# A change to a kernel

A Trainium2 kernel in Tile. Each change is traced through the code before it is run; then its result is given, and at the end why.

## The inputs

From the reference program:

~~~python
D_MODEL = 1024
BATCH = 1
SEQ = 512
DEPTH = 1
DEC_BATCH = 8
DEC_SEQ = 8
PAST_LEN = 4096
PAGE_SIZE = 128
MIX_WIDTH = 2 * D_MODEL
SSD_WIDTH = MIX_WIDTH // 2
RWKV_WIDTH = MIX_WIDTH - SSD_WIDTH
SSD_HEAD_DIM = 64
SSD_HEADS = SSD_WIDTH // SSD_HEAD_DIM
SSD_GROUPS = 2
SSD_HPG = SSD_HEADS // SSD_GROUPS
SSD_STATE = 128
SSD_CONV = 4
SSD_CHUNK = 128
SSD_CONV_DIM = SSD_WIDTH + 2 * SSD_GROUPS * SSD_STATE
RWKV_HEAD_DIM = 64
RWKV_HEADS = RWKV_WIDTH // RWKV_HEAD_DIM
DECAY_LORA = 64
AAA_LORA = 64
GATE_LORA = 128
RWKV_PROJ = 3 * RWKV_WIDTH + DECAY_LORA + AAA_LORA + GATE_LORA
IN_PROJ = SSD_WIDTH + SSD_CONV_DIM + SSD_HEADS + RWKV_PROJ
IN_SPLITS = (SSD_WIDTH, SSD_WIDTH + SSD_CONV_DIM, SSD_WIDTH + SSD_CONV_DIM + SSD_HEADS)
XBC_SPLITS = (SSD_WIDTH, SSD_WIDTH + SSD_GROUPS * SSD_STATE)
RWKV_SPLITS = (RWKV_WIDTH, 2 * RWKV_WIDTH, 3 * RWKV_WIDTH, 3 * RWKV_WIDTH + DECAY_LORA,
               3 * RWKV_WIDTH + DECAY_LORA + AAA_LORA)
PLE_DIM = 256
~~~

The reference program's inputs, by name, type and shape:

~~~text
x_prompt: float32 [1, 512, 1024]
x_sample: float32 [8, 8, 1024]
state_ssm: float32 [1, 8, 16, 64, 128]
state_conv: float32 [1, 8, 3, 1536]
state_wkv: float32 [1, 8, 16, 64, 64]
state_shift: float32 [1, 8, 1, 3328]
p_prompt: float32 [1, 1, 512, 256]
p_sample: float32 [1, 8, 8, 256]
norm_mix: float32 [1, 1024]
w_in: float32 [1, 1024, 5904]
conv_w: float32 [1, 4, 1536]
conv_b: float32 [1, 1536]
dt_bias: float32 [1, 16]
a_log: float32 [1, 16]
d_skip: float32 [1, 16]
ssd_norm: float32 [1, 1024]
shift_mu: float32 [1, 3328]
w0: float32 [1, 1024]
w2: float32 [1, 64, 1024]
a0: float32 [1, 1024]
a2: float32 [1, 64, 1024]
g2: float32 [1, 128, 1024]
k_k: float32 [1, 1024]
k_a: float32 [1, 1024]
r_k: float32 [1, 1024]
ln_x_w: float32 [1, 1024]
ln_x_b: float32 [1, 1024]
w_out: float32 [1, 2048, 1024]
norm_ffn: float32 [1, 1024]
w_gate: float32 [1, 1024, 2816]
w_up: float32 [1, 1024, 2816]
w_down: float32 [1, 2816, 1024]
norm_ple: float32 [1, 1024]
w_ple_gate: float32 [1, 1024, 1024]
w_ple_proj: float32 [1, 256, 1024]
norm_final: float32 [1024]
~~~

## The kernel

This version passes the check below. Parts that the changes do not touch are left out, as marked.

~~~python
import math
from contextlib import ExitStack
import concourse.bass as bass
import concourse.tile as tile
from concourse import mybir
from concourse.masks import make_identity
F32 = mybir.dt.float32
F32R = mybir.dt.float32r
AF = mybir.ActivationFunctionType
ALU = mybir.AluOpType
AX = mybir.AxisListType
PSUM = bass.MemoryType.PSUM
DRAM = bass.MemoryType.DRAM
P = 128
D = 1024
NT = 576
ND = 64
HALF = 288
KT = D // P
NFF = 22
C_DECAY = math.exp(-0.5)
EPS = 1e-6
GN_EPS = 64e-5
PV = {}
_at = 0
for _name, _n in (
    ("norm_mix", 8), ("shift_mu", 26), ("w0", 8), ("a0", 8), ("k_k", 8), ("k_a", 8), ("r_k", 8),
    ("ln_x_w", 8), ("ln_x_b", 8), ("conv_w", 48), ("conv_b", 12), ("d_skip", 8), ("ssd_norm", 8),
    ("norm_ffn", 8), ("norm_ple", 8), ("norm_final", 8),
# ... lines 30 to 32 left out
PV_COLS = _at
NSLOT = 10
SLOT = 603
RW_LORA, RW_GATE = 24, 25
G0AT = 5
NHELD = 1
PLE = 0
ZF = (2, 2, 1, 1)
FILL = (5, 4, 4, 4)
FP = ((1, 0, 1, 0, 1, 0, 0, 0), (1, 0, 1, 0, 1, 0, 0, 0), (1, 0, 1, 0, 1, 0, 0, 0), (1, 0, 0, 0, 1, 0, 0, 3))
def in_tiles(q):
    return [8 + 2 * q, 9 + 2 * q, 2 * q, 2 * q + 1, 16 + 2 * q, 17 + 2 * q]
CONV_BC = [8, 9, 10, 11]
CONV_X = [0, 1, 2, 3, 4, 5, 6, 7]
def projections():
    rest = [("xbc", c) for c in CONV_BC] + [("dt", 0)] + [("xbc", c) for c in CONV_X] + [("z", c) for c in range(8)]
    out = []
    for q in range(4):
        out += [(q, c) for c in in_tiles(q)]
        out += rest[:FILL[q]]
        rest = rest[FILL[q]:]
    return out + rest
def hybrid_step(ctx, tc, A):
    nc = tc.nc
    V, S, G, T = nc.vector, nc.scalar, nc.gpsimd, nc.tensor
    dbg = A.get("dbg")
    mark = A.get("mark", lambda s: None)
    cp = ctx.enter_context(tc.tile_pool(name="cp", bufs=1))
    wp = ctx.enter_context(tc.tile_pool(name="wp", bufs=2))
    xp = ctx.enter_context(tc.tile_pool(name="xp", bufs=8))
    lin = ctx.enter_context(tc.tile_pool(name="lin", bufs=2, space=PSUM))
    dp = ctx.enter_context(tc.tile_pool(name="dp", bufs=1, space=DRAM))
    uid = [0]
    def nm(s):
        uid[0] += 1
        return f"{s}_{uid[0]}"
    def act(out, in_, func=AF.Copy, scale=1.0, bias=0.0):
        S.activation(out, in_, func, bias=bias, scale=scale)
    lins, turn = [lin], [0]
    def lin_bank():
        turn[0] += 1
        return lins[turn[0] // 2 % len(lins)].tile([P, 1024], F32, tag="lin", name=nm("lin"))
    def lin_ps(off=224):
        return lin_bank()[:, off:off + NT]
    def bank(pool, tag, bufs):
        return pool.tile([P, 512], F32, tag=tag, name=nm(tag), bufs=bufs)
    HV = ((0, HALF), (HALF, NT))
    WIN = ((0, 0, 128), (1, 128, 128), (2, 256, 128), (3, 384, 128), (4, 448, 128))
    def const(name, shape, dt=F32):
        return cp.tile(shape, dt, tag=name, name=name)
# ... lines 83 to 88 left out
    V.tensor_scalar(nega[:], nega[:], -1.0, None, ALU.mult)
    def par(name, i=0):
        at, _ = PV[name]
        return pv[:, at + i:at + i + 1]
# ... lines 93 to 106 left out
    def keep(out, pattern, base, cm, op=ALU.is_ge):
        G.affine_select(out=out, in_=out, pattern=pattern, compare_op=op, fill=0.0, base=base,
                        channel_multiplier=cm)
# ... lines 110 to 126 left out
    at, _ = PV["w0"]
    V.tensor_scalar(hw[:, 0:16], pv[:, at:at + 16], 0.5, None, ALU.mult)
    at, _ = PV["conv_w"]
    V.tensor_scalar(hw[:, 16:76], pv[:, at:at + 60], 0.5, None, ALU.mult)
    omu = const("omu", [P, 26])
    at, n = PV["shift_mu"]
    V.tensor_scalar(omu[:], pv[:, at:at + n], -1.0, 1.0, ALU.mult, ALU.add)
    hka = const("hka", [P, 16])
    at, n = PV["k_a"]
# ... lines 136 to 139 left out
    def split(src, pool, tags, shape, lo_eng=None, hi=None, lo=None, **kw):
        hi = hi if hi is not None else pool.tile(shape, F32R, tag=tags[0], name=nm(tags[0]), **kw)
        lo = lo if lo is not None else pool.tile(shape, F32R, tag=tags[1], name=nm(tags[1]), **kw)
        act(hi[:], src)
        flip[0] += 1
        eng = lo_eng or (G if flip[0] % 2 else V)
        eng.tensor_tensor(lo[:], src, hi[:].bitcast(F32), ALU.subtract)
        return hi, lo
    def wsplit(src, n, hi=None, lo=None):
        raw = wp.tile([P, 512], F32, tag="raw", name=nm("raw"), bufs=3)
        nc.sync.dma_start(raw[:, 0:n], src)
        if hi is None:
            hi = wp.tile([P, 512], F32R, tag="whi", name=nm("whi"))
            lo = wp.tile([P, 512], F32R, tag="wlo", name=nm("wlo"))
        act(hi[:, 0:n], raw[:, 0:n])
        flip[0] += 1
        eng = G if flip[0] % 2 else V
        eng.tensor_tensor(lo[:, 0:n], raw[:, 0:n], hi[:, 0:n].bitcast(F32), ALU.subtract)
        return hi, lo
    ahead = []
    def wload(nk, hi=None, lo=None):
        if ahead:
            return ahead.pop(0)
        n = nk * P
        src = A["wts"][wat[0]:wat[0] + P * n].rearrange("(p n) -> p n", p=P)
        wat[0] += P * n
        return wsplit(src, n, hi, lo)
    def mm3(ps, whi, wlo, xhi, xlo, first, last, halves=None):
        for a, b in halves or HV:
            T.matmul(ps[:, a:b], whi, xhi[:, a:b], start=first, stop=False)
            T.matmul(ps[:, a:b], whi, xlo[:, a:b], start=False, stop=False)
            T.matmul(ps[:, a:b], wlo, xhi[:, a:b], start=False, stop=last)
    def linear(xs, ps):
        nk = len(xs)
        for k in range(0, nk, 4):
            b = min(4, nk - k)
            hi, lo = wload(b)
            for i in range(b):
                xh, xl = xs[k + i]
                mm3(ps, hi[:, i * P:(i + 1) * P], lo[:, i * P:(i + 1) * P], xh, xl, k + i == 0, k + i == nk - 1)
    def fsum(ps, w, x):
        for a, b in HV:
            T.matmul(ps[:, a:b], w, x[:, a:b], start=True, stop=True)
    mix = ExitStack()
    sp = mix.enter_context(tc.tile_pool(name="sp", bufs=1, side="right"))
    s2_ = ExitStack()
    s2 = s2_.enter_context(tc.tile_pool(name="s2", bufs=1, side="right"))
    early_ = ExitStack()
    se = early_.enter_context(tc.tile_pool(name="se", bufs=1))
    sq_ = mix.enter_context(tc.tile_pool(name="sq", bufs=1, space=PSUM))
    rmask = se.tile([P, NT], mybir.dt.bfloat16, tag="rmask", name="rmask")
# ... lines 191 to 193 left out
    sst = se.tile([P, 26, 9], F32, tag="sst", name="sst")
    nc.sync.dma_start(sst[:], A["s_shift"])
    sho = se.tile([P, 26, 9], F32, tag="sho", name="sho")
    def cx_ps():
        return bank(sq_, "cx", 2)
    def tr_ps():
        return bank(sq_, "tr", 1)
    def cb_ps():
        return bank(sq_, "cb", 1)
    def slot(name, shape=None, dt=F32):
        return se.tile(shape or [P, NT], dt, tag="s", name=nm(name), bufs=NSLOT)
    def cslot(name, shape=None, dt=F32):
        return sp.tile(shape or [P, NT], dt, tag="cv", name=nm(name), bufs=3)
    def dram(name, n, shape=(P, NT)):
        return [dp.tile(list(shape), F32, tag=f"{name}{j}", name=f"{name}_d{j}") for j in range(n)]
    gate_d, yr_d, pp_d, bv_d = dram("gate", 8), dram("yr", 8), dram("pp", 8), dram("bv", 8)
    xbc_d, sz_d = dram("xbc", 12), dram("sz", 8)
    dt_d = dp.tile([16, NT], F32, tag="dt", name="dt_d")
    mark('norm')
    xr = []
    for k in range(KT):
        x = slot("x")
        nc.sync.dma_start(x[:], A["xT"][k])
        xr.append(x)
        if k == 1:
            w0 = wload(4)
    ahead.append(w0)
    xu = [(se, sp)[i].tile([P, KT, NT], F32R, tag=f"G{i}", name=nm("xu")) for i in range(2)]
    XU, accs = [], [None, None]
    for k in range(KT):
        hi, lo = xu[0][:, k], xu[1][:, k]
        act(hi, xr[k][:], AF.Identity, scale=par("norm_mix", k))
        V.scalar_tensor_tensor(lo, xr[k][:], par("norm_mix", k), hi.bitcast(F32), ALU.mult, ALU.subtract)
        XU.append((hi, lo))
    for k in range(KT):
        sq = (se, sp)[k % 2].tile([P, NT], F32, tag=f"bk{k % 2}", name=nm("sq"), bufs=2)
        act(sq[:], xr[k][:], AF.Square)
        if accs[k % 2] is not None:
            (G, V)[k % 2].tensor_tensor(sq[:], sq[:], accs[k % 2][:], ALU.add)
        accs[k % 2] = sq
    V.tensor_tensor(accs[0][:], accs[0][:], accs[1][:], ALU.add)
    r0 = sp.tile([P, NT], F32, tag="gt", name=nm("rstd"), bufs=2)
    def rstd_by_token(acc, scale, a=0, b=NT, banks=None):
        t = None if banks else lin_bank()
        n = (b - a) // P
        ws = [(a + i * P, 0) for i in range(n)] + [(b - P, 64)] * ((b - a) % P // 64)
        st = banks[1][:, 96:96 + len(ws)] if banks else t[:, 600:600 + len(ws)]
        for i, (c, _) in enumerate(ws):
            T.matmul(st[:, i:i + 1], acc[:, c:c + P], ones[:, 0:1], start=True, stop=True)
        rn = cp.tile([P, 5], F32, tag="rn5", name=nm("rn5"), bufs=2)
        act(rn[:, 0:len(ws)], st, AF.Sqrt, scale=scale, bias=eps_t[:, 0:1])
        V.reciprocal(rn[:, 0:len(ws)], rn[:, 0:len(ws)])
        for i, (c, p) in enumerate(ws):
            o = c + p - a
            o = banks[o // 512][:, o % 512:o % 512 + P - p] if banks else t[:, o:o + P - p]
            T.matmul(o, rn[p:P, i:i + 1].to_broadcast([P - p, P]), ident[p:P, p:P],
                     start=True, stop=True)
        return None if banks else t[:, 0:b - a]
    def inv_rms():
        act(r0[:], rstd_by_token(accs[0], 1.0 / D))
    X = []
    def norm_x(n):
        for k in range(len(X), len(X) + n):
            V.scalar_tensor_tensor(xr[k][:], xr[k][:], par("norm_mix", k), r0[:], ALU.mult, ALU.mult)
            X.append(split(xr[k][:], xp, ("xhi", "xlo"), [P, NT]))
    def shifted(c, early=False, odd=False):
        ps = lin_ps()
        if early:
            linear(XU, ps)
            if early is not True:
                early()
            u = se.tile([P, NT], F32, tag="ar", name=nm("u"), bufs=2)
            V.tensor_tensor(u[:], ps, r0[:], ALU.mult)
            ps = u[:]
        else:
            linear(X, ps)
        t = sp.tile([P, NT], F32, tag="vo", name=nm("rw"), bufs=2) if odd else slot("rw")
        act(t[:], ps, AF.Identity, scale=omu[:, c:c + 1])
        mu = par("shift_mu", c)
        V.scalar_tensor_tensor(t[:, 0:65:8], sst[:, c, :], mu, t[:, 0:65:8], ALU.mult, ALU.add)
        V.scalar_tensor_tensor(t[:, ND + 1:NT], ps[:, ND:NT - 1], mu, t[:, ND + 1:NT], ALU.mult, ALU.add)
        t8, p8 = (a[:, 0:ND].rearrange("p (b t) -> p b t", b=8) for a in (t, ps))
        V.scalar_tensor_tensor(t8[:, :, 1:8], p8[:, :, 0:7], mu, t8[:, :, 1:8], ALU.mult, ALU.add)
        act(sho[:, c, 0:8], ps[:, 7:64:8])
        act(sho[:, c, 8:9], ps[:, NT - 1:NT])
        return t
    def conved(c):
        ps = lin_ps()
        linear(X, ps)
        cst = se.tile([P, 27], F32, tag="cst", name=nm("cst"), bufs=2)
        nc.sync.dma_start(cst[:], A["s_conv"][:, c, :])
        cso = se.tile([P, 27], F32, tag="cso", name=nm("cso"), bufs=2)
        E = cslot("E", [P, SLOT])
# ... lines 287 to 306 left out
    def zed(c):
        ps = lin_ps()
        linear(X, ps)
        h = cslot("hz")
        act(h[:], ps, AF.Copy, scale=0.5)
        th = cslot("thz")
        act(th[:], ps, AF.Tanh, scale=0.5)
        V.scalar_tensor_tensor(h[:], th[:], 1.0, h[:], ALU.add, ALU.mult)
        nc.sync.dma_start(sz_d[c][:], h[:])
    def dts():
        hi, lo = wsplit(A["wdt"], P)
        ps = lin_ps()[0:16]
# ... lines 319 to 326 left out
        V.scalar_tensor_tensor(x[:], x[:], 0.0, e[:], ALU.max, ALU.add)
        nc.sync.dma_start(dt_d[:], x[:])
    mark('lora')
    ul = shifted(RW_LORA, inv_rms)
    act(ul[0:64, :], ul[0:64, :], AF.Tanh)
    UL = split(ul[:], se, ("ulh", "ull"), [P, NT], bufs=1)
    def gate_in():
        ug = shifted(RW_GATE, True)
        act(ug[:], ug[:], AF.Tanh, scale=0.5)
        V.tensor_scalar(ug[:], ug[:], 0.5, 0.5, ALU.mult, ALU.add)
        return split(ug[:], sp, ("vo", "vo"), [P, NT], bufs=2)
    def gates(ugh):
        for h in range(2):
            gh, gl = wsplit(A["wg2"][:, h * 512:h * 512 + 512], 512)
            for jj in range(4):
                ps = lin_ps()
                mm3(ps, gh[:, jj * P:(jj + 1) * P], gl[:, jj * P:(jj + 1) * P], ugh[0], ugh[1], True, True)
                g = slot("g")
                act(g[:], ps)
                nc.sync.dma_start(gate_d[h * 4 + jj][:], g[:])
# ... lines 347 to 350 left out
    H = (slice(0, 64), slice(64, 128))
    jj2 = (0, 1)
    inverses = []
    for i in range(2):
        TT = (se, sp)[i].tile([P, 9, 2, 64], F32, tag=f"TT{i}", name=f"TT{i}")
        G.memset(TT[:], 0.0)
        inverses.append(TT)
    g9 = lambda t: t.rearrange("p (g t) -> p g t", g=9)
    class Quarter:
        pass
    todo = projections()
    Q = [Quarter() for _ in range(4)]
    for q, s in enumerate(Q):
        s.q, s.t = q, []
    def fill(n=1):
        for _ in range(min(n, len(todo))):
            which, c = todo.pop(0)
            mark(f'in{which}')
            if which == "xbc":
                conved(c)
            elif which == "z":
                zed(c)
            elif which == "dt":
                dts()
            else:
                Q[which].t.append(shifted(c, which == 0, which % 2 and len(Q[which].t) > 3))
    def fill_at(s, i):
        fill(FP[s.q][i])
    def fill_for(s):
        while len(s.t) < 6:
            fill()
        s.k, s.r, s.v = s.t[0:2], s.t[2:4], s.t[4:6]
    def token_sums(st, jj, sq):
        for w, a, n in WIN:
            T.matmul(st[:, w * 4 + jj * 2:w * 4 + jj * 2 + 2], sq[:, a:a + n], blk[:, 0:P:64], start=True, stop=True)
    def inv_norm(st, tag, scale, eps):
        rn = sp.tile([P, 20], F32, tag=tag, name=nm(tag), bufs=2)
        if eps:
            act(rn[:], st[:, 0:20], AF.Sqrt, scale=scale, bias=eps_t[:, 1:2])
        else:
            act(rn[:], st[:, 0:20], AF.Sqrt)
            V.tensor_scalar(rn[:], rn[:], 1e-12, None, ALU.max)
        V.reciprocal(rn[:], rn[:])
        return rn
    def by_channel(rn, jj, psum, tag):
        rnv = rn[:].rearrange("p (w h) -> p w h", w=5)[:, :, jj * 2:jj * 2 + 2].unsqueeze(3)
        if tag:
            rx = sp.tile([P, 5, 2, 64], F32, tag=tag, name=nm(tag), bufs=1)
            V.tensor_copy(rx[:], rnv.to_broadcast([P, 5, 2, 64]))
            rx4 = rx[:, 4]
        else:
            rx = slot("rx", [P, 4, 2, 64])
            V.tensor_copy(rx[:], rnv[:, 0:4].to_broadcast([P, 4, 2, 64]))
            rx4 = s2.tile([P, 2, 64], F32, tag="rx4", name=nm("rx4"))
            V.tensor_copy(rx4[:], rnv[:, 4].to_broadcast([P, 2, 64]))
        ps = psum()
        for w, a, n in WIN[:4]:
            T.matmul(ps[:, a:a + n], rx[:, w].rearrange("p a b -> p (a b)"), ident[:], start=True, stop=True)
        yield 0, 512, ps[:, 0:512]
        ps = psum()
        T.matmul(ps[:, 0:64], rx4[64:128].rearrange("p a b -> p (a b)"), ident[64:128, 64:128], start=True, stop=True)
        yield 512, NT, ps[:, 0:64]
    def prep(s):
        q = s.q
        mark(f'prep{q}')
        mid = q in (1, 2)
        s.AR = (se if mid else sp).tile([P, 2, 9, 64], F32, tag="ar" if mid else "arz", name=nm("ar"), bufs=1 + mid)
        s.G = (se, sp)[q % 2].tile([P, 9, 4, 128], F32, tag=f"G{q % 2}", name=nm("G"))
        s.PC = sp.tile([P, 2, 16], F32, tag="pc", name=nm("pc"), bufs=2)
        s.BK = []
        wl = wsplit(A["wl2"][:, q * 256:q * 256 + 256], 256)
        def lora(rows, jj, bias):
            ps = lin_ps()
            r = slice(rows * 64, rows * 64 + 64)
            c = slice(jj * P, jj * P + P)
            mm3(ps, wl[0][r, c], wl[1][r, c], UL[0][r, :], UL[1][r, :], True, True)
            t = slot("lo")
            act(t[:], ps, AF.Tanh, scale=0.5, bias=bias)
            return t
        st = cb_ps()
        for jj in jj2:
            j = 2 * q + jj
            sq = slot("sqk")
            act(sq[:], s.k[jj][:], AF.Square, scale=par("k_k", j))
            token_sums(st, jj, sq)
        fill_at(s, 0)
        mark(f'prep{q}')
        rn = inv_norm(st, "rn", 1.0, 0.0)
        for jj in jj2:
            j = 2 * q + jj
# ... lines 441 to 449 left out
            act(ip[:], ip[:], AF.Exp, scale=C_DECAY)
            V.tensor_tensor(s.AR[:, jj], g9(r[:]), g9(pb[:, 1:NT + 1]), ALU.mult)
            for e in range(2):
                act(s.G[H[e], :, 2 * jj + e, 64:128], s.AR[H[e], jj])
            G.tensor_copy(s.PC[:, jj, 0:8], pb[:, 8:65:8])
            G.tensor_copy(s.PC[:, jj, 8:16], pb[:, 128:NT + 1:64])
            G.memset(pb[:, 0:65:8], 1.0)
            G.memset(pb[:, 128:NT:64], 1.0)
            kk = slot("kk")
            for a0, b0, ps in by_channel(rn, jj, cb_ps, ""):
                V.scalar_tensor_tensor(kk[:, a0:b0], k[:, a0:b0], par("k_k", j), ps, ALU.mult, ALU.mult)
            bk = (se, sp)[q % 2].tile([P, 9, 2, 64], F32, tag=f"bk{q % 2}", name=nm("bk"), bufs=2)
            V.tensor_tensor(pb[:, 0:NT], kk[:], pb[:, 0:NT], ALU.mult)
            for e in range(2):
                act(s.G[H[e], :, 2 * jj + e, 0:64], g9(pb[H[e], 0:NT]))
# ... lines 465 to 467 left out
            for e in range(2):
                h = H[e]
                V.scalar_tensor_tensor(bk[h, :, e, :], g9(kk[h, :]), 0.5, g9(ip[h, :]), ALU.mult, ALU.mult)
                G.tensor_tensor(bk[h, :, 1 - e, :], g9(a[h, :]), g9(ip[h, :]), ALU.mult)
            V.scalar_tensor_tensor(r[:], r[:], par("r_k", j), a[:], ALU.mult, ALU.mult)
            fill_at(s, 2 + 2 * jj)
            mark(f'prep{q}')
# ... lines 475 to 478 left out
            nc.sync.dma_start(bv_d[j][:], t[:])
            s.BK.append(bk)
    def gram(s):
        mark(f'gram{s.q}')
        s.Lst = s2.tile([P, 9, 2, 64], F32, tag="Lst", name=nm("Lst"))
        for gs in ((0,), (1, 2), (3, 4), (5, 6), (7, 8)):
# ... lines 485 to 487 left out
            ps = lin.tile([P, 1024], F32, tag="lin", name=nm("lin"))
# ... lines 489 to 494 left out
            for e in range(2):
                pv5 = ps[:, e * 512:e * 512 + n * 256].rearrange("p (g h a t) -> p g h a t", g=n, h=2, a=2)
                V.tensor_tensor(s.Lst[H[e], gl], pv5[H[e], :, :, 0, :],
                                mk[H[e], 0].unsqueeze(1).unsqueeze(1).to_broadcast([64, n, 2, 64]), ALU.mult)
                act(s.G[H[1 - e], gl, e:4:2, 0:64], pv5[H[1 - e], :, :, 0, :])
                act(s.G[:, gl, e:4:2, 64:128], pv5[:, :, :, 1, :])
            for jj in jj2:
                G.tensor_tensor(s.G[:, gl, 2 * jj:2 * jj + 2, 64:128], s.G[:, gl, 2 * jj:2 * jj + 2, 64:128],
                                mk[:, 1].unsqueeze(1).unsqueeze(1).to_broadcast([P, n, 2, 64]), ALU.mult)
            for e in range(2):
                x = H[1 - e]
# ... lines 506 to 513 left out
    def decayed(s):
        for jj in jj2:
            t = s.BK[jj][:, 1:9].rearrange("p g a t -> p g (a t)")
            G.tensor_tensor(t, t, s.PC[:, jj, 8:16].unsqueeze(2).to_broadcast([P, 8, P]), ALU.mult)
    def solve(s):
        q = s.q
        mark(f'solve{q}')
        Ld = dp.tile([2, 2, 18, 32, 32], F32, tag=f"Ld{q}", name=f"Ld{q}")
        s.Td = dp.tile([2, 2, 18, 32, 32], F32, tag=f"Td{q}", name=f"Td{q}")
        s.Ad = dp.tile([2, 18, 32, 32], F32, tag=f"Ad{q}", name=f"Ad{q}")
        NB = 72
# ... lines 525 to 529 left out
        L = sp.tile([NB, 32, 32], F32, tag="L", name=nm("L"))
        nc.sync.dma_start(L[:], Ld[:].rearrange("z e g s t -> (z e g) s t"))
        Tt = s2.tile([NB, 32, 32], F32, tag="Tt", name=nm("Tt"))
# ... lines 533 to 535 left out
        tmp = s2.tile([NB, 256], F32, tag="tmp", name=nm("tmp"))
# ... lines 537 to 545 left out
    def combine(s):
        mark(f'comb{s.q}')
        TT = s.TT = inverses[s.q % 2]
        AA = s2.tile([P, 9, 2, 32], F32, tag="AA", name=nm("AA"))
# ... lines 550 to 584 left out
    def load_states(s):
        t = sp.tile([P, 8, 2, 64], F32, tag="L", name=nm("S0"))
        nc.sync.dma_start(t[:], A["s_wkv"][s.q])
        return t
    def start_states(s):
        S0 = load_states(s)
        Zp = cb_ps()
        Zv = Zp[:, 0:256].rearrange("p (j a t) -> p j a t", j=2, a=2)
        for jj in jj2:
            for e in range(2):
                ar = s.G[H[e], 0, 2 * jj + e, :].rearrange("p (a t) -> p a t", a=2)
                for b in range(8):
                    T.matmul(Zv[H[e], jj, :, b * 8:b * 8 + 8], S0[H[e], b, jj, :], ar[:, :, b * 8:b * 8 + 8],
                             start=True, stop=True)
        s.Z = sp.tile([P, 2, 2, 64], F32, tag="Z", name=nm("Z"))
        act(s.Z[:], Zv)
    def chain(s):
        TT = s.TT
        q, AR, Gt, BK, vv, PC = s.q, s.AR, s.G, s.BK, s.v, s.PC
        mark(f'chain{q}')
        SUV = [None] * 9
        def suv(g):
            if SUV[g] is None:
                SUV[g] = sp.tile([P, 2, 2, 2, 64], F32, tag="suv", name=nm("suv"), bufs=3)
            return SUV[g]
        def vput(g, e, ps):
            h = H[1 - e]
            src = ps[h].rearrange("p (j c) -> p j c", j=2)[:, :, e * 64:e * 64 + 64]
            act(suv(g)[h, :, e, :, :], src.unsqueeze(2).to_broadcast([64, 2, 2, 64]))
        def vwin(w):
            ps = tr_ps()
            for jj in jj2:
                T.transpose(ps[:, jj * P:(jj + 1) * P], vv[jj][:, w * 64:w * 64 + 128], ident[:])
            return ps[:, 0:256]
        bkt = {}
        def bktok(g):
            ps = tr_ps()
            for jj in jj2:
                T.transpose(ps[:, jj * P:(jj + 1) * P], BK[jj][:, g].rearrange("p a t -> p (a t)"), ident[:])
            t = sp.tile([P, 2, P], F32, tag="bkt", name=nm("bkt"), bufs=2)
            act(t[:].rearrange("p a c -> p (a c)"), ps[:, 0:256])
            bkt[g] = t
        def core(g):
# ... lines 628 to 633 left out
            xs = sp.tile([P, 2, 64], F32, tag="xs", name=nm("xs"), bufs=2)
            act(xs[:], xw[:, 0:2, :])
            ups = cx_ps()
            uw = ups[:].rearrange("p (j v) -> p j v", j=8)
            for jj in jj2:
                for e in range(2):
                    T.matmul(uw[H[e], jj, :], TT[H[e], g, jj, :], xs[H[e], jj, :], start=True, stop=True)
            act(sv[H[0], :, 0, 1, :], uw[H[0], 0:2, :], scale=-1.0)
            V.tensor_scalar(sv[H[1], :, 1, 1, :], uw[H[1], 0:2, :], -1.0, None, ALU.mult)
        def outp(g):
            sv = suv(g)
            ops = cx_ps()
            ow = ops[:].rearrange("p (j t) -> p j t", j=8)
            for jj in jj2:
                for e in range(2):
                    rho = s.Z[H[e], jj, 1, :] if g == 0 else AR[H[e], jj, g]
                    T.matmul(ow[H[e], jj, :], sv[H[e], jj, e, 0, :], rho, start=True, stop=False)
                    T.matmul(ow[H[e], jj, :], sv[:, jj, e, 1, :], Gt[:, g, 2 * jj + e, 64:128], start=False, stop=True)
            act(AR[:, :, g], ow[:, 0:2, :])
        def prompt_state(g):
            sv = suv(g)
            dps = cx_ps()
            dw = dps[:].rearrange("p (j v) -> p j v", j=8)
            for jj in jj2:
                for e in range(2):
                    T.matmul(dw[H[e], jj, :], bkt[g][:, jj, e * 64:e * 64 + 64], sv[:, jj, e, 1, :],
                             start=True, stop=True)
            so = None
            if g == 8:
                so = sp.tile([P, 2, 64], F32, tag="xs", name=nm("so"), bufs=2)
            for jj in jj2:
                for e in range(2):
                    h = H[e]
                    dst = so[h, jj] if g == 8 else suv(g + 1)[h, jj, e, 0, :]
                    V.scalar_tensor_tensor(dst, sv[h, jj, e, 0, :], PC[h, jj, 7 + g:8 + g], dw[h, jj, :],
                                           ALU.mult, ALU.add)
            if g == 8:
                nc.sync.dma_start(A["o_wkv_p"][q], so[:])
        def sampled():
            S0 = load_states(s)
            bktok(0)
            core(0)
            sv = suv(0)
            for jj in jj2:
                dps = cx_ps()
                for e in range(2):
                    um = sp.tile([P, 8, 64], F32, tag="gt", name=nm("um"), bufs=2)
                    G.tensor_tensor(um[:], sv[:, jj, e, 1, :].unsqueeze(1).to_broadcast([P, 8, 64]),
                                    dmb[:].unsqueeze(2).to_broadcast([P, 8, 64]), ALU.mult)
                    T.matmul(dps[H[e], :], bkt[0][:, jj, e * 64:e * 64 + 64], um[:].rearrange("p b v -> p (b v)"),
                             start=True, stop=True)
                V.tensor_tensor(S0[:, :, jj, :], dps[:].rearrange("p (b v) -> p b v", b=8), S0[:, :, jj, :], ALU.add)
                G.tensor_tensor(S0[:, :, jj, :], S0[:, :, jj, :], PC[:, jj, 0:8].unsqueeze(2).to_broadcast([P, 8, 64]),
                                ALU.mult)
            nc.sync.dma_start(A["o_wkv_s"][q], S0[:])
            outp(0)
        edge = tr_ps()
        for jj in jj2:
            T.matmul(edge[H[1], jj * P:jj * P + 64], vv[jj][H[0], 0:64], ident[H[0], 0:64], start=True, stop=True)
            T.matmul(edge[H[0], jj * P + 64:jj * P + 128], vv[jj][H[1], 512:576], ident[H[1], 64:128],
                     start=True, stop=True)
        vlast = sp.tile([64, 2, 64], F32, tag="vl", name=nm("vl"))
# ... lines 696 to 702 left out
        for e in range(2):
            G.tensor_copy(suv(0)[H[e], :, e, 0, :], ident[H[e], H[e]].unsqueeze(1).to_broadcast([64, 2, 64]))
        for g in range(1, 9):
            if g < 8:
# ... lines 707 to 709 left out
            else:
                act(suv(8)[0:64, :, 1, :, :], vlast[:].unsqueeze(2).to_broadcast([64, 2, 2, 64]))
            bktok(g)
            core(g)
# ... lines 714 to 716 left out
                sampled()
    YR = []
    def gate_bonus(j):
        if j < 6:
            gt, y = (sp.tile([P, NT], F32, tag="gt", name=nm(n), bufs=2)[:] for n in ("gt", "bvl"))
        else:
            t = sp.tile([P, 2, NT], F32, tag="bk1", name=nm("gb"), bufs=2)
            gt, y = t[:, 0], t[:, 1]
        nc.sync.dma_start(gt, gate_d[j][:])
        nc.sync.dma_start(y, bv_d[j][:])
        return gt, y
    def head_norm(s, ahead=()):
        q = s.q
        mark(f'gn{q}')
        st = tr_ps()[:, 0:20]
        Oc = []
        for jj in jj2:
            o = s.AR[:, jj].rearrange("p g t -> p (g t)")
            sq = sp.tile([P, NT], F32, tag="gt", name=nm("gsq"), bufs=2)
            for a, b in HV:
                pp = cx_ps()
                T.matmul(pp[:, 0:HALF], cen[:], o[:, a:b], start=True, stop=True)
                V.tensor_copy(o[:, a:b], pp[:, 0:HALF])
                act(sq[:, a:b], pp[:, 0:HALF], AF.Square)
            token_sums(st, jj, sq)
            Oc.append(o)
        rn = inv_norm(st, "gnr", 1.0 / 64, GN_EPS)
        for jj in jj2:
            j = 2 * q + jj
            o = Oc[jj]
            gt, y = ahead.pop(0) if ahead else gate_bonus(j)
            for a, b, ps in by_channel(rn, jj, cx_ps, "rxg"):
                V.scalar_tensor_tensor(o[:, a:b], o[:, a:b], par("ln_x_w", j), ps, ALU.mult, ALU.mult)
            (V if q == 3 else G).tensor_tensor(y, y, o, ALU.add)
            V.scalar_tensor_tensor(y, y, par("ln_x_b", j), gt, ALU.add, ALU.mult)
            if q < 3:
                nc.sync.dma_start(yr_d[j][:], y)
            else:
                YR.append(split(y, xp, ("xhi", "xlo"), [P, NT], lo_eng=G))
            if dbg:
                nc.sync.dma_start(A["d_yr"][j], y)
    def inverse(s):
        solve(s)
        fill_at(s, 7)
        combine(s)
    for s in Q:
# ... lines 763 to 770 left out
        if s.q < 3:
            inverse(s)
            chain(s)
            head_norm(s)
    while todo and todo[0][0] != "z":
        fill()
    nc.sync.dma_start(A["o_shift"], sho[:])
    early_.close()
    mix2 = ExitStack()
    me = mix2.enter_context(tc.tile_pool(name="me", bufs=1, reuse_waits="tile"))
    EARLY = ("r16", "bc", "xs", "tk", "Bt", "CBm", "CBd", "k4", "al", "dr", "DEC", "idr", "cmask")
    late = []
    def mt(name, shape, tag=None, bufs=1, dt=F32):
        tag = tag or name
        return (me if tag in EARLY else late[0] if tag == "xe" else late[1]).tile(shape, dt, tag=tag, name=nm(name), bufs=bufs)
    def r_ps():
        return bank(late[2], "r", 1)
    def y_ps():
        return bank(late[2], "y", 1)
    def d_ps():
        return bank(late[2], "d", 2)
    SW = ((0, 64), (64, 128), (192, 128), (320, 128), (448, 128))
    n4 = [0]
    def k4(name, shape, dt=F32):
        n4[0] += 1
        soon = (n4[0] - 1) % 9 < 5
        return mt(name, shape, tag="k4" if soon else "k4z", bufs=5 if soon else 4, dt=dt)
    def ple_proj():
        mark('ple_proj')
        PT = []
        for k in range(2):
            t = cslot("pt") if PLE == 0 else mt("yl", [P, NT], bufs=2)
            nc.sync.dma_start(t[:], A["pT"][k])
            PT.append(split(t[:], xp, ("xhi", "xlo"), [P, NT]))
        for c2 in range(4):
            hi, lo = wload(4)
            for i in range(2):
                c = 2 * c2 + i
                ps = lin_ps()
                for k in range(2):
                    o = (2 * i + k) * P
                    mm3(ps, hi[:, o:o + P], lo[:, o:o + P], PT[k][0], PT[k][1], k == 0, k == 1)
                t = cslot("pp") if PLE == 0 else mt("yl", [P, NT], bufs=2)
                act(t[:], ps)
                nc.sync.dma_start(pp_d[c][:], t[:])
    h16 = lambda t: t.rearrange("p (h v) -> p h v", v=64)
    def ssd():
# ... lines 818 to 830 left out
        BT, CT = BC[0:2], BC[2:4]
# ... lines 832 to 856 left out
        ps = big[:, 0:512]
# ... lines 858 to 867 left out
        ps = big[:, 512:1024]
        T.matmul(ps[:, 0:192], ones[0:16, :], dr[:].rearrange("p a b -> p (a b)"), start=True, stop=True)
        DEC = mt("DEC", [P, 12, 16])
# ... lines 871 to 932 left out
        def sampled_start():
            mark('ssddec')
            for h2 in range(2):
                R = d_ps()
# ... lines 937 to 957 left out
        def sampled(b):
            mark('ssddec')
            hd = mt("hd", [P, D], bufs=2)
            nc.sync.dma_start(hd[:], A["s_ssm"][b])
            yo = d_ps()
            for h in range(16):
                T.matmul(yo[(h % 2) * 64:(h % 2) * 64 + 64, (h // 2) * 8:(h // 2) * 8 + 8],
                         hd[:, h * 64:h * 64 + 64], cd[:, h, b * 8:b * 8 + 8], start=True, stop=True)
            bm = mt("bm", [64, 256], bufs=2)
            V.tensor_scalar(bm[:], Bt[0:64, 0, :], dmb[0:64, b:b + 1], None, ALU.mult)
            V.tensor_tensor(yoff[:, :, b * 8:b * 8 + 8], yoff[:, :, b * 8:b * 8 + 8],
                            yo[:, 0:64].rearrange("p (j t) -> p j t", j=8), ALU.add)
            for g in range(2):
                c = slice(g * 512, g * 512 + 512)
                G.tensor_tensor(h16(hd[:, c]), h16(hd[:, c]),
                                DEC[:, 4 + b, g * 8:g * 8 + 8].unsqueeze(2).to_broadcast([P, 8, 64]), ALU.mult)
                ps = d_ps()
                T.matmul(ps[:], bm[:, g * P:g * P + P], xed[0:64, c], start=True, stop=True)
                V.tensor_tensor(hd[:, c], hd[:, c], ps[:], ALU.add)
            nc.sync.dma_start(A["o_ssm_s"][b], hd[:])
        def prompt(j):
# ... lines 979 to 981 left out
            for e in range(2):
                h = 2 * j + e
                R = r_ps()
# ... lines 985 to 1002 left out
        def gated(g):
# ... lines 1004 to 1023 left out
            for i in range(4):
# ... lines 1025 to 1029 left out
                split(xs[j][:], None, (None, None), None, lo_eng=(V, G)[i % 2], hi=y2[:, 0], lo=y2[:, 1])
                YS.append((y2[:, 0], y2[:, 1]))
        sampled_start()
        for j in range(8):
# ... lines 1034 to 1041 left out
    YS = []
    steps = ssd()
    next(steps)
    inverse(Q[3])
    s2_.close()
    late.append(mix2.enter_context(tc.tile_pool(name="mf", bufs=1, reuse_waits="tile")))
    next(steps)
# ... lines 1049 to 1052 left out
    fill(99)
    if PLE == 0:
        ple_proj()
    def y_part(j, t):
        nc.sync.dma_start(t[:], yr_d[j][:])
        YR.append(split(t[:], xp, ("xhi", "xlo"), [P, NT], lo_eng=G))
    mark('yr')
    for j in range(6):
        y_part(j, cslot("yl"))
    mark('woutR')
    held = []
    for c in range(NHELD):
        ps = lin_ps()
        ws = []
        for k in range(8):
            if k % 4 == 0:
                hi, lo = wload(4)
            w = [t[:, k % 4 * P:k % 4 * P + P] for t in (hi, lo)]
            if k < 6:
                mm3(ps, *w, *YR[k], k == 0, False)
            else:
                ws.append(w)
        held.append((ps, ws))
    with tc.high_priority():
        head_norm(Q[3], [gate_bonus(6), gate_bonus(7)])
    mix.close()
    hp = ctx.enter_context(tc.tile_pool(name="hp", bufs=8, side="right", reuse_waits="tile"))
    late.append(mix2.enter_context(tc.tile_pool(name="mz", bufs=1, side="right", reuse_waits="tile")))
    late.append(mix2.enter_context(tc.tile_pool(name="ps2", bufs=1, space=PSUM, reuse_waits="tile")))
    hs = []
    def residual(c, ps):
        mark('woutR')
        h = hp.tile([P, NT], F32, tag="h", name=nm("h"))
        xl = mt("yl", [P, NT], bufs=2)
        nc.sync.dma_start(xl[:], A["xT"][c])
        V.tensor_tensor(h[:], ps, xl[:], ALU.add)
        hs.append(h)
    mark('woutR')
    for c, (ps, ws) in enumerate(held):
# ... lines 1092 to 1095 left out
        pass
    for c in range(NHELD, 8):
        mark('woutR')
        if c == PLE:
            ple_proj()
            mark('woutR')
        ps = lin_ps()
        linear(YR, ps)
        residual(c, ps)
    if PLE == 8:
        ple_proj()
    def after(c, h, gname, pool, tag, bufs, state):
        t = pool.tile([P, NT], F32, tag=tag, name=nm("hg"), bufs=bufs)
        V.tensor_scalar(t[:], h[:], par(gname, c), None, ALU.mult)
        state["x"].append(split(t[:], xp, ("xhi", "xlo"), [P, NT]))
        sq = pool.tile([P, NT], F32, tag=tag, name=nm("hsq"), bufs=bufs)
        act(sq[:], h[:], AF.Square)
        if c:
            (V if c == 7 else G).tensor_tensor(sq[:], sq[:], state["acc"][:], ALU.add)
        state["acc"] = sq
    def rstd_of(state):
        r = hp.tile([P, NT], F32, tag="rstd", name=nm("rstd"), bufs=1)
        act(r[:], rstd_by_token(state["acc"], 1.0 / D))
        return r
    mark('woutS')
    st = {"x": []}
    for c in range(8):
        ps = lin_ps()
        linear(YS, ps)
        V.tensor_tensor(hs[c][:], ps, hs[c][:], ALU.add)
        after(c, hs[c], "norm_ffn", me, "xs", 8, st)
    if dbg:
        for c in range(8):
            nc.sync.dma_start(A["d_h1"][c], hs[c][:])
    rs = rstd_of(st)
    mix2.close()
    mark('ffn')
    fp = ctx.enter_context(tc.tile_pool(name="fp", bufs=1, reuse_waits="tile"))
    lins.append(ctx.enter_context(tc.tile_pool(name="lin2", bufs=2, space=PSUM, reuse_waits="tile")))
    def ft(name, bufs=9):
        return fp.tile([P, NT], F32, tag="f", name=nm(name), bufs=bufs)
    XF = st["x"]
    AF2 = []
    for f in range(NFF):
        ps = lin_ps()
        linear(XF, ps)
        s_ = ft("sg")
        V.tensor_tensor(s_[:], ps, rs[:], ALU.mult)
        act(s_[:], s_[:], AF.Silu)
        ps = lin_ps()
        linear(XF, ps)
        V.tensor_tensor(s_[:], ps, s_[:], ALU.mult)
        AF2.append(split(s_[:], fp, (f"ah{f}", f"al{f}"), [P, NT], lo_eng=G))
    st = {"x": []}
    for c in range(8):
        ps = lin_ps()
        linear(AF2, ps)
        t = ft("dn")
        V.tensor_tensor(t[:], ps, rs[:], ALU.mult)
        G.tensor_tensor(hs[c][:], hs[c][:], t[:], ALU.add)
        after(c, hs[c], "norm_ple", fp, "f", 9, st)
    rs = rstd_of(st)
    mark('ple')
    XF = st["x"]
    WP, PL = [], []
    for c in range(8):
        pl = fp.tile([P, NT], F32, tag=f"a{'hl'[c // 6]}{16 + c % 6}", name=nm("pl"))
        nc.sync.dma_start(pl[:], pp_d[c][:])
        PL.append(pl)
    for a, b in ((0, 320), (320, NT)):
        n = b - a
        acc = None
        for c in range(8):
            if a == 0:
                WP.append([wload(4, *(fp.tile([P, 512], F32R, tag=f"a{p}{2 * c + i}", name=nm("wp")) for p in "hl"))
                           for i in range(2)])
            ps = lin_bank()[:, 0:n]
            for k in range(KT):
                hi, lo = (w[:, k % 4 * P:k % 4 * P + P] for w in WP[c][k // 4])
                xh, xl = (x[:, a:b] for x in XF[k])
                T.matmul(ps, hi, xh, start=k == 0, stop=False)
                T.matmul(ps, hi, xl, start=False, stop=False)
                T.matmul(ps, lo, xh, start=False, stop=k == KT - 1)
            t = ft("pg")[:, 0:n]
            sq = ft("sq")[:, 0:n]
            h = hs[c][:, a:b]
            V.tensor_tensor(t, ps, rs[:, a:b], ALU.mult)
            act(t, t, AF.Sigmoid)
            V.tensor_tensor(t, t, PL[c][:, a:b], ALU.mult)
            V.tensor_tensor(h, h, t, ALU.add)
            if c < 7:
                act(sq, h, AF.Square)
            else:
                V.tensor_tensor(sq, h, h, ALU.mult)
            if c:
                (V if c == 7 else G).tensor_tensor(sq, sq, acc, ALU.add)
            acc = sq
        ps = rstd_by_token(acc, 1.0 / D, 0, n)
        rl = ft("rs")[:, 0:n]
        act(rl, ps)
        for c in range(8):
            h = hs[c][:, a:b]
            if c in (2, 5):
                act(h, h, AF.Copy, scale=par("norm_final", c))
                G.tensor_tensor(h, h, rl, ALU.mult)
            else:
# ... lines 1202 to 1207 left out
    def cm(a, n=None):
        return np.ascontiguousarray(a.reshape(-1, P, *a.shape[1:]).swapaxes(0, 1))
# ... lines 1210 to 1241 left out
    def put(w, ks, cs):
        k = len(ks)
        b = w.reshape(-1, P, w.shape[1])[ks, :, cs * P:cs * P + P]
        blocks.append(np.ascontiguousarray(b.swapaxes(0, 1)).reshape(-1))
    def put_tile(w, k0, nk, c):
        k = 0
        while k < nk:
            b = min(4, nk - k)
            put(w, list(range(k0 + k, k0 + k + b)), c)
            k += b
# ... lines 1252 to 1273 left out
SHAPES = {
# ... lines 1275 to 1277 left out
NAMES = ("xT", "pT", "pv", "sm16", "s_shift", "s_conv", "s_ssm", "s_wkv", "wl2", "wg2", "wdt", "wts")
def kernel(**inputs):
# ... lines 1280 to 1284 left out
    A = {}
    for name in NAMES:
        a = arrays[name]
        A[name] = nc.dram_tensor(name, a.shape, mybir.dt.from_np(a.dtype), kind="ExternalInput").ap()
    for name, shape in SHAPES.items():
        A[name] = nc.dram_tensor(name, shape, F32, kind="ExternalOutput").ap()
# ... lines 1291 to 1297 left out
    sp = r["o_ssm_p"].reshape(P, 16, 64).transpose(1, 2, 0)
# ... lines 1299 to 1310 left out
~~~

## The check

Each version is built for the chip and then run in the instruction-level simulator with its race detector on. The run must end, and the outputs must be finite and agree with the reference within bounds. A version can fail by a data race, a semaphore race, a deadlock, NaN or inf, wrong values, a read of memory that it has not written, or a refusal by the build. The simulator fills memory that was never written with NaN and refuses most reads of bytes that still belong to an earlier tile. Tile gives a tile its slot at its first write; tiles of one tag take their slots in the order in which the code first writes them, while other ready work may be reordered; a deadlock over slots is found when the kernel is built. The race detector takes semaphore waits and drains, with what follows from them, as order. Queue order serves between TensorE's matmuls and transposes, except in the row-tile case below; on another engine it does not order a compute instruction's write after an earlier compute instruction's read, whatever the distance. It also counts as data races, when nothing orders them, two engines on one PSUM bank and 32-partition quadrant, reads included; two matmuls from different row tiles of one tiling mode into one bank and quadrant; and two Pool instructions in which different Q7 cores both read or both write the same 16 partitions, the cores being counted from each operand's start partition. A wait on an engine's compute instruction covers its earlier compute instructions. Most reads of SBUF or PSUM bytes last written under another tensor's name are refused, padding included.

## Change 1, to the kernel above

~~~diff
--- before.py
+++ after.py
@@ -35,8 +35,9 @@
 SLOT = 603
 RW_LORA, RW_GATE = 24, 25
 G0AT = 5
-NHELD = 1
+NHELD = 0
 PLE = 0
+SQP = (1, 4)
 ZF = (2, 2, 1, 1)
 FILL = (5, 4, 4, 4)
 FP = ((1, 0, 1, 0, 1, 0, 0, 0), (1, 0, 1, 0, 1, 0, 0, 0), (1, 0, 1, 0, 1, 0, 0, 0), (1, 0, 0, 0, 1, 0, 0, 3))
@@ -180,6 +181,9 @@
     def fsum(ps, w, x):
         for a, b in HV:
             T.matmul(ps[:, a:b], w, x[:, a:b], start=True, stop=True)
+    hp = ctx.enter_context(tc.tile_pool(name="hp", bufs=1, side="right"))
+    def pair(name, shape=None):
+        return hp.tile(shape or [P, 2, NT], F32, tag="h", name=nm(name), bufs=4)
     mix = ExitStack()
     sp = mix.enter_context(tc.tile_pool(name="sp", bufs=1, side="right"))
     s2_ = ExitStack()
@@ -211,28 +215,34 @@
     dt_d = dp.tile([16, NT], F32, tag="dt", name="dt_d")
     mark('norm')
     xr = []
+    early_w = [wload(4)]
     for k in range(KT):
         x = slot("x")
         nc.sync.dma_start(x[:], A["xT"][k])
         xr.append(x)
-        if k == 1:
-            w0 = wload(4)
-    ahead.append(w0)
+        if k == 3:
+            early_w.append(wload(4))
+    ahead += early_w
     xu = [(se, sp)[i].tile([P, KT, NT], F32R, tag=f"G{i}", name=nm("xu")) for i in range(2)]
-    XU, accs = [], [None, None]
+    XU = []
     for k in range(KT):
         hi, lo = xu[0][:, k], xu[1][:, k]
         act(hi, xr[k][:], AF.Identity, scale=par("norm_mix", k))
         V.scalar_tensor_tensor(lo, xr[k][:], par("norm_mix", k), hi.bitcast(F32), ALU.mult, ALU.subtract)
         XU.append((hi, lo))
+    accs = {}
     for k in range(KT):
-        sq = (se, sp)[k % 2].tile([P, NT], F32, tag=f"bk{k % 2}", name=nm("sq"), bufs=2)
-        act(sq[:], xr[k][:], AF.Square)
-        if accs[k % 2] is not None:
-            (G, V)[k % 2].tensor_tensor(sq[:], sq[:], accs[k % 2][:], ALU.add)
-        accs[k % 2] = sq
-    V.tensor_tensor(accs[0][:], accs[0][:], accs[1][:], ALU.add)
-    r0 = sp.tile([P, NT], F32, tag="gt", name=nm("rstd"), bufs=2)
+        sq = pair("sq", [P, NT]) if k % 2 else se.tile([P, NT], F32, tag="bk0", name=nm("sq"), bufs=2)
+        e = G if k in SQP else V
+        if e is G:
+            G.tensor_tensor(sq[:], xr[k][:], xr[k][:], ALU.mult)
+        else:
+            act(sq[:], xr[k][:], AF.Square)
+        if e in accs:
+            e.tensor_tensor(sq[:], sq[:], accs[e][:], ALU.add)
+        accs[e] = sq
+    V.tensor_tensor(accs[V][:], accs[V][:], accs[G][:], ALU.add)
+    r0 = pair("rstd", [P, NT])
     def rstd_by_token(acc, scale, a=0, b=NT, banks=None):
         t = None if banks else lin_bank()
         n = (b - a) // P
@@ -249,8 +259,10 @@
             T.matmul(o, rn[p:P, i:i + 1].to_broadcast([P - p, P]), ident[p:P, p:P],
                      start=True, stop=True)
         return None if banks else t[:, 0:b - a]
-    def inv_rms():
-        act(r0[:], rstd_by_token(accs[0], 1.0 / D))
+    banks = cx_ps(), cx_ps()
+    rstd_by_token(accs[V], 1.0 / D, banks=banks)
+    act(r0[:, 0:512], banks[0][:])
+    act(r0[:, 512:NT], banks[1][:, 0:64])
     X = []
     def norm_x(n):
         for k in range(len(X), len(X) + n):
@@ -260,8 +272,6 @@
         ps = lin_ps()
         if early:
             linear(XU, ps)
-            if early is not True:
-                early()
             u = se.tile([P, NT], F32, tag="ar", name=nm("u"), bufs=2)
             V.tensor_tensor(u[:], ps, r0[:], ALU.mult)
             ps = u[:]
@@ -327,7 +337,7 @@
         V.scalar_tensor_tensor(x[:], x[:], 0.0, e[:], ALU.max, ALU.add)
         nc.sync.dma_start(dt_d[:], x[:])
     mark('lora')
-    ul = shifted(RW_LORA, inv_rms)
+    ul = shifted(RW_LORA, True)
     act(ul[0:64, :], ul[0:64, :], AF.Tanh)
     UL = split(ul[:], se, ("ulh", "ull"), [P, NT], bufs=1)
     def gate_in():
@@ -384,7 +394,7 @@
         for w, a, n in WIN:
             T.matmul(st[:, w * 4 + jj * 2:w * 4 + jj * 2 + 2], sq[:, a:a + n], blk[:, 0:P:64], start=True, stop=True)
     def inv_norm(st, tag, scale, eps):
-        rn = sp.tile([P, 20], F32, tag=tag, name=nm(tag), bufs=2)
+        rn = hp.tile([P, 20], F32, tag=tag, name=nm(tag), bufs=2)
         if eps:
             act(rn[:], st[:, 0:20], AF.Sqrt, scale=scale, bias=eps_t[:, 1:2])
         else:
@@ -395,7 +405,7 @@
     def by_channel(rn, jj, psum, tag):
         rnv = rn[:].rearrange("p (w h) -> p w h", w=5)[:, :, jj * 2:jj * 2 + 2].unsqueeze(3)
         if tag:
-            rx = sp.tile([P, 5, 2, 64], F32, tag=tag, name=nm(tag), bufs=1)
+            rx = hp.tile([P, 5, 2, 64], F32, tag="rstd", name=nm(tag), bufs=1)
             V.tensor_copy(rx[:], rnv.to_broadcast([P, 5, 2, 64]))
             rx4 = rx[:, 4]
         else:
@@ -414,7 +424,8 @@
         q = s.q
         mark(f'prep{q}')
         mid = q in (1, 2)
-        s.AR = (se if mid else sp).tile([P, 2, 9, 64], F32, tag="ar" if mid else "arz", name=nm("ar"), bufs=1 + mid)
+        shape = [P, 2, 9, 64]
+        s.AR = se.tile(shape, F32, tag="ar", name=nm("ar"), bufs=2) if mid else pair("ar", shape)
         s.G = (se, sp)[q % 2].tile([P, 9, 4, 128], F32, tag=f"G{q % 2}", name=nm("G"))
         s.PC = sp.tile([P, 2, 16], F32, tag="pc", name=nm("pc"), bufs=2)
         s.BK = []
@@ -458,7 +469,8 @@
             kk = slot("kk")
             for a0, b0, ps in by_channel(rn, jj, cb_ps, ""):
                 V.scalar_tensor_tensor(kk[:, a0:b0], k[:, a0:b0], par("k_k", j), ps, ALU.mult, ALU.mult)
-            bk = (se, sp)[q % 2].tile([P, 9, 2, 64], F32, tag=f"bk{q % 2}", name=nm("bk"), bufs=2)
+            shape = [P, 9, 2, 64]
+            bk = pair("bk", shape) if q % 2 else se.tile(shape, F32, tag="bk0", name=nm("bk"), bufs=2)
             V.tensor_tensor(pb[:, 0:NT], kk[:], pb[:, 0:NT], ALU.mult)
             for e in range(2):
                 act(s.G[H[e], :, 2 * jj + e, 0:64], g9(pb[H[e], 0:NT]))
@@ -676,11 +688,12 @@
             sv = suv(0)
             for jj in jj2:
                 dps = cx_ps()
+                ums = pair("um", [P, 2, 8, 64])
                 for e in range(2):
-                    um = sp.tile([P, 8, 64], F32, tag="gt", name=nm("um"), bufs=2)
-                    G.tensor_tensor(um[:], sv[:, jj, e, 1, :].unsqueeze(1).to_broadcast([P, 8, 64]),
+                    um = ums[:, e]
+                    G.tensor_tensor(um, sv[:, jj, e, 1, :].unsqueeze(1).to_broadcast([P, 8, 64]),
                                     dmb[:].unsqueeze(2).to_broadcast([P, 8, 64]), ALU.mult)
-                    T.matmul(dps[H[e], :], bkt[0][:, jj, e * 64:e * 64 + 64], um[:].rearrange("p b v -> p (b v)"),
+                    T.matmul(dps[H[e], :], bkt[0][:, jj, e * 64:e * 64 + 64], um.rearrange("p b v -> p (b v)"),
                              start=True, stop=True)
                 V.tensor_tensor(S0[:, :, jj, :], dps[:].rearrange("p (b v) -> p b v", b=8), S0[:, :, jj, :], ALU.add)
                 G.tensor_tensor(S0[:, :, jj, :], S0[:, :, jj, :], PC[:, jj, 0:8].unsqueeze(2).to_broadcast([P, 8, 64]),
@@ -717,27 +730,35 @@
                 sampled()
     YR = []
     def gate_bonus(j):
-        if j < 6:
-            gt, y = (sp.tile([P, NT], F32, tag="gt", name=nm(n), bufs=2)[:] for n in ("gt", "bvl"))
-        else:
-            t = sp.tile([P, 2, NT], F32, tag="bk1", name=nm("gb"), bufs=2)
-            gt, y = t[:, 0], t[:, 1]
+        t = pair("gb")
+        gt, y = t[:, 0], t[:, 1]
         nc.sync.dma_start(gt, gate_d[j][:])
         nc.sync.dma_start(y, bv_d[j][:])
         return gt, y
     def head_norm(s, ahead=()):
         q = s.q
         mark(f'gn{q}')
-        st = tr_ps()[:, 0:20]
+        if q < 3:
+            st, psum = tr_ps()[:, 0:20], cx_ps
+        else:
+            halves = []
+            def psum():
+                if not halves:
+                    t = lin_bank()
+                    halves.extend((t[:, 0:512], t[:, 512:1024]))
+                return halves.pop(0)
         Oc = []
+        sqs = pair("gsq")
         for jj in jj2:
             o = s.AR[:, jj].rearrange("p g t -> p (g t)")
-            sq = sp.tile([P, NT], F32, tag="gt", name=nm("gsq"), bufs=2)
+            sq = sqs[:, jj]
             for a, b in HV:
-                pp = cx_ps()
+                pp = psum()
                 T.matmul(pp[:, 0:HALF], cen[:], o[:, a:b], start=True, stop=True)
                 V.tensor_copy(o[:, a:b], pp[:, 0:HALF])
                 act(sq[:, a:b], pp[:, 0:HALF], AF.Square)
+            if q == 3 and jj == 0:
+                st = pp[:, 300:320]
             token_sums(st, jj, sq)
             Oc.append(o)
         rn = inv_norm(st, "gnr", 1.0 / 64, GN_EPS)
@@ -745,7 +766,7 @@
             j = 2 * q + jj
             o = Oc[jj]
             gt, y = ahead.pop(0) if ahead else gate_bonus(j)
-            for a, b, ps in by_channel(rn, jj, cx_ps, "rxg"):
+            for a, b, ps in by_channel(rn, jj, psum, "rxg"):
                 V.scalar_tensor_tensor(o[:, a:b], o[:, a:b], par("ln_x_w", j), ps, ALU.mult, ALU.mult)
             (V if q == 3 else G).tensor_tensor(y, y, o, ALU.add)
             V.scalar_tensor_tensor(y, y, par("ln_x_b", j), gt, ALU.add, ALU.mult)
@@ -1073,19 +1094,20 @@
             else:
                 ws.append(w)
         held.append((ps, ws))
+    mix.close()
+    late.append(mix2.enter_context(tc.tile_pool(name="mz", bufs=1, side="right", reuse_waits="tile")))
+    late.append(mix2.enter_context(tc.tile_pool(name="ps2", bufs=1, space=PSUM, reuse_waits="tile")))
     with tc.high_priority():
         head_norm(Q[3], [gate_bonus(6), gate_bonus(7)])
-    mix.close()
-    hp = ctx.enter_context(tc.tile_pool(name="hp", bufs=8, side="right", reuse_waits="tile"))
-    late.append(mix2.enter_context(tc.tile_pool(name="mz", bufs=1, side="right", reuse_waits="tile")))
-    late.append(mix2.enter_context(tc.tile_pool(name="ps2", bufs=1, space=PSUM, reuse_waits="tile")))
-    hs = []
+    hs, hpair = [], []
     def residual(c, ps):
         mark('woutR')
-        h = hp.tile([P, NT], F32, tag="h", name=nm("h"))
+        if c % 2 == 0:
+            hpair.append(pair("h"))
+        h = hpair[-1][:, c % 2]
         xl = mt("yl", [P, NT], bufs=2)
         nc.sync.dma_start(xl[:], A["xT"][c])
-        V.tensor_tensor(h[:], ps, xl[:], ALU.add)
+        V.tensor_tensor(h, ps, xl[:], ALU.add)
         hs.append(h)
     mark('woutR')
     for c, (ps, ws) in enumerate(held):
@@ -1096,7 +1118,7 @@
         pass
     for c in range(NHELD, 8):
         mark('woutR')
-        if c == PLE:
+        if c == PLE > 0:
             ple_proj()
             mark('woutR')
         ps = lin_ps()
@@ -1106,27 +1128,27 @@
         ple_proj()
     def after(c, h, gname, pool, tag, bufs, state):
         t = pool.tile([P, NT], F32, tag=tag, name=nm("hg"), bufs=bufs)
-        V.tensor_scalar(t[:], h[:], par(gname, c), None, ALU.mult)
+        V.tensor_scalar(t[:], h, par(gname, c), None, ALU.mult)
         state["x"].append(split(t[:], xp, ("xhi", "xlo"), [P, NT]))
         sq = pool.tile([P, NT], F32, tag=tag, name=nm("hsq"), bufs=bufs)
-        act(sq[:], h[:], AF.Square)
+        act(sq[:], h, AF.Square)
         if c:
             (V if c == 7 else G).tensor_tensor(sq[:], sq[:], state["acc"][:], ALU.add)
         state["acc"] = sq
     def rstd_of(state):
-        r = hp.tile([P, NT], F32, tag="rstd", name=nm("rstd"), bufs=1)
-        act(r[:], rstd_by_token(state["acc"], 1.0 / D))
-        return r
+        r = hp.tile([P, 640], F32, tag="rstd", name=nm("rstd"), bufs=1)
+        act(r[:, 0:NT], rstd_by_token(state["acc"], 1.0 / D))
+        return r[:, 0:NT]
     mark('woutS')
     st = {"x": []}
     for c in range(8):
         ps = lin_ps()
         linear(YS, ps)
-        V.tensor_tensor(hs[c][:], ps, hs[c][:], ALU.add)
+        V.tensor_tensor(hs[c], ps, hs[c], ALU.add)
         after(c, hs[c], "norm_ffn", me, "xs", 8, st)
     if dbg:
         for c in range(8):
-            nc.sync.dma_start(A["d_h1"][c], hs[c][:])
+            nc.sync.dma_start(A["d_h1"][c], hs[c])
     rs = rstd_of(st)
     mix2.close()
     mark('ffn')
@@ -1140,7 +1162,7 @@
         ps = lin_ps()
         linear(XF, ps)
         s_ = ft("sg")
-        V.tensor_tensor(s_[:], ps, rs[:], ALU.mult)
+        V.tensor_tensor(s_[:], ps, rs, ALU.mult)
         act(s_[:], s_[:], AF.Silu)
         ps = lin_ps()
         linear(XF, ps)
@@ -1151,8 +1173,8 @@
         ps = lin_ps()
         linear(AF2, ps)
         t = ft("dn")
-        V.tensor_tensor(t[:], ps, rs[:], ALU.mult)
-        G.tensor_tensor(hs[c][:], hs[c][:], t[:], ALU.add)
+        V.tensor_tensor(t[:], ps, rs, ALU.mult)
+        G.tensor_tensor(hs[c], hs[c], t[:], ALU.add)
         after(c, hs[c], "norm_ple", fp, "f", 9, st)
     rs = rstd_of(st)
     mark('ple')
~~~

### Trace

**Step 1. The hunks in order.**
- Constants: `NHELD = 0`, new `SQP = (1, 4)`.
- New pool `hp` (right side, below `sp`); `pair` gives tag "h", bufs=4.
- Norm: two early weight blocks instead of one; squares split between G and ScalarE, their adds between G and V; odd squares and `r0` move to `pair`.
- `rstd_by_token` now runs once over two "cx" banks, before the lora projection. `inv_rms` and the `early()` call go.
- `rn`, `gnr` and `rxg` move from `sp` to `hp`; `rxg` takes tag "rstd".
- AR of quarters 0 and 3, `bk` of odd quarters, `um`, `gsq` and `gb` move to `pair`.
- `head_norm(Q[3])` takes PSUM from `lin` halves and is issued after `mix.close()`.
- Residual `h` becomes halves of pairs; `hs[c]` is an AP; `c == PLE > 0`; `rs` is a 640-column tile seen through 0:576.

**Step 2. Weight order.** Does the second early block belong to the first `linear`? `ahead` is empty during both calls, so each takes the next 4·P block of `wts`. `ahead += early_w` follows. `linear(XU, ps)` for RW_LORA has nk=8 and asks for 4 and 4, which pops both in order. Tags "whi"/"wlo" have 2 slots, both held until that linear; no other `wsplit` comes between in the printed lines. For output 0 of woutR the old held path loaded k=0 and k=4, and `linear(YR)` does the same, so the stream is unchanged.

**Step 3. Squares.** By hand: k=0 V, bk0 slot 0. k=1 G, pair slot 0, `accs[G]`=sq1. k=2 V, bk0 slot 1, adds sq0. k=3 V, pair slot 1, adds sq2. k=4 G, bk0 slot 0 (sq0 was read at k=2), adds sq1. k=5 V, pair slot 2, adds sq3. k=6 V, bk0 slot 1 (sq2 was read at k=3). k=7 V, pair slot 3. The final add takes sq7 and sq4, so all eight are in once. `r0` is the fifth pair; it is first written after the final add, when sq1, sq3 and sq5 have had their last readers. The Pool operands are SBUF and all start at partition 0. Values hold.

**Step 4. `rstd_by_token` with banks.** n=4, so `ws` is (0,0), (128,0), (256,0), (384,0), (448,64). `st` is banks[1] columns 96:101. Outputs: o=0,128,256,384 in banks[0]; o=512 gives `banks[1][:, 0:64]`. Could that last matmul disturb `st`, being in one bank with it? ScalarE reads `st` into `rn` first, and the matmul needs the reciprocal of `rn`, so it is behind that read. Every matmul is start and stop, so no partial sum can be lost when bits of the bank are cleared. The copies cover 0:512 and 512:576, all of `r0`. `cx_ps` is defined above this line, and both cx slots are free at this point.

**Step 5. Slots of tag "h": can the order block?** Four slots.
Quarter 0: `r0`, then AR0 (both possibly live), um, um, gsq, gb, gb rotate over two slots; each release depends only on earlier code.
Quarter 1: bk, bk held until `bktok(8)`; um, um use the others; gsq and the gbs follow as these free.
Quarter 2 holds none through the chain.
Quarter 3: AR3, bk, bk leave one slot. um of jj=0 is released by its two matmuls, then um of jj=1 takes it. The arguments `[gate_bonus(6), gate_bonus(7)]` are evaluated first, so the order is gb6, gb7, gsq: with AR3 exactly four, after bk and um are gone.
The residual pairs then wait for gsq, gb and AR3, whose readers lie in `head_norm`, which needs no h. No cycle shows. The loop head around `prep` is left out; the code order of `prep` against the previous `head_norm` cannot be read there.

**Step 6. `head_norm(Q[3])` PSUM.** Calls of `psum`: 2 per jj in the centring loop, 2 per jj in `by_channel`, so 8 calls and 4 lin tiles A, B, C, D with 2 slots. `st = pp[:, 300:320]` lies in A's second bank, beyond the 288 columns used. Is `st` alive when jj=1 writes it? A is still referenced through `inv_norm`; B has the other slot. A's last reader is the Sqrt in `inv_norm`, which precedes C. B is free after its copies, so C and D have room. Token sums write A's second bank after the V copy and the ScalarE square of that bank; Tile orders same-bank accesses of one tile. In C the second half is another bank than the first, so a read of the first half does not meet the write. `st` is bound on both branches before use.

**Step 7. Does `head_norm(Q[3])` touch closed pools?** After `mix.close()`, `sp` and `sq_` are gone. AR3, gsq, gb, `rn` and `rx` are in `hp`; `pv`, `cen`, `blk`, `ident` are constants by their use; the split goes to `xp`; PSUM comes from `lin`. `tr_ps` and `cx_ps` are used only under `q < 3`. `mz` and `ps2` open with `reuse_waits="tile"`, so their tiles wait on the old accesses.

**Step 8. Shapes and names.** um is 2·8·64=1024 and AR and bk 1152 columns, within the 1152 of the tag. `um.rearrange` is on an AP of [P,8,64]. `rx` is 640 columns, as `rs` now is; only 0:576 of `rs` is written and read, and `rs[:, a:b]` slices that. `rs` for ple reuses the single slot after the last `dn` multiply. `hs[c][:, a:b]` works on an AP. With PLE=0, `0 == 0 > 0` is false, so `ple_proj` runs once, at its earlier place.

**Step 9. Space.** `sp` loses arz 4608, bk1 9216, gt 4608, rxg 2560, rn and gnr 384 (80 bytes each, padded to 96): 21376 bytes. `hp` holds 18432+2560+384=21376, the same sum. Late, the old `hp` was 20736, so growth is 640 bytes. In the FFN phase: fp 122112, xp 36864, wp 14336, hp 21376, sum 194688, plus a few KiB of constants, against about 212992. For the ssd phase the tags of `mz` and `mf` are partly left out, so that total cannot be formed.

**Step 10. Lin pool turn.** The number of `lin_bank` calls changes, so `turn // 2 % 2` may start elsewhere once `lin2` exists. Each pool has two slots, and either phase only alternates pools; no value depends on it.

**Step 11. Weighing.** No fault followed from a printed line. The riskiest new access is `st` in the bank of `pp`; the order of the reads before `token_sums` and the life of A up to `inv_norm` close it. The tightest allocation is AR3, gb6, gb7, gsq in four slots, which fits. A pass is expected, with the unseen loop head and ssd space as the remainder.

Verdict before the run: it passes the check (chance of passing: 82 in 100).

### Result

The version passed the check.

## Why change 1 passed

A near version deadlocked:

~~~text
DeadlockException: Deadlock detected!
Tile lin_1208_7850 (needed by I-7851, InstMatmult from kernel.py::757) is waiting for a slot of tag 'lin' of pool 'lin' (bufs=2); all of that tag's slots are held by lin_1197_7774, lin_1207_7838.
Tile whi_1369_8764 (needed by I-8766, InstActivation from kernel.py::71) is waiting for a slot of tag 'whi' of pool 'wp' (bufs=2); all of that tag's slots are held by whi_1202_7807, whi_1366_8734.
Tile hd_1253_8129 (needed by I-8130, InstDMACopy from kernel.py::982) is waiting for a slot of tag 'hd' of pool 'mz' (bufs=2); all of that tag's slots are held by hd_1236_8025, hd_1248_8098.
[cut]
~~~

From that version to this one:

~~~diff
--- before.py
+++ after.py
@@ -36,5 +36,5 @@
 RW_LORA, RW_GATE = 24, 25
 G0AT = 5
-NHELD = 1
+NHELD = 0
 PLE = 0
 SQP = (1, 4)
@@ -1119,5 +1119,5 @@
     for c in range(NHELD, 8):
         mark('woutR')
-        if c == PLE:
+        if c == PLE > 0:
             ple_proj()
             mark('woutR')
~~~

The easiest place to break is the PSUM of `head_norm(Q[3])`, which now comes from the two-slot tag "lin". The code calls `psum()` twice per tile, so the centring of the first `jj` fills one lin tile, and `st = pp[:, 300:320]` keeps it until `inv_norm` reads `st`. That read follows the `token_sums` of the second `jj`, whose centring needs another lin tile. Two slots must therefore be free at once.

`NHELD = 0` keeps this right. The held loop runs no trips, so no output sits open in a lin slot.

The near version had `NHELD = 1`. Its `held` output took a slot and could finish only with `YR[6]` and `YR[7]`, which `head_norm(Q[3])` itself makes. The message fits: lin_1208 waits while lin_1197 and lin_1207 hold all slots. Likely lin_1197 is the held output, lin_1207 the tile with `st`, and lin_1208 the second `jj`. The waits on whi and hd are likely knock-on effects.

With `range(NHELD, 8)` now starting at 0, `c == PLE` would be true and `ple_proj` would run a second time; `c == PLE > 0` stops that (not run). The rule, that a tile waits while its tag's slots are held, is stated in the message; the lifetimes come from the code.

The trace in hindsight. The forecast was right. Step 6 decided it: four lin tiles, the life of A up to the Sqrt, and "B has the other slot". That last claim holds only because nothing is held, and the trace never ties it to `NHELD = 0`, so the real reason was reached in part. Step 8 closed the `ple_proj` guard from the code.



Step 5 left the loop head unseen, step 7 took `cen` and `blk` as constants "by their use", and step 9 could not total the ssd phase. The pass settles that this build finds no slot deadlock and fits in memory; it settles nothing about the chip.

To carry over. When a routine is moved onto a PSUM tag with few slots, count the tiles it holds at once together with any accumulation left open around it, above all one that can finish only with that routine's output.
